# A change to a kernel

A Trainium2 kernel in Tile. Each change is traced through the code before it is run; then its result is given, and at the end why.

## The inputs

From the reference program:

~~~python
D_MODEL = 1024
BATCH = 1
SEQ = 256
DEPTH = 2
N_MIXERS = 2
N_HEADS = 16
HEAD_DIM = D_MODEL // N_HEADS
MOBA_BLOCK = 256
MOBA_TOPK = 3
Q_CHUNK = 32
ROPE_THETA = 10000.0
CONV_WIDTH = 3
D_FF = 2816
RMS_EPS = 1e-6
NEG_INF = -1e30
N_CONV_LAYERS = (DEPTH + 1) // 2
N_ATTN_LAYERS = DEPTH // 2
DEPTH_2 = 1
HEAD_DIM_2 = 64
Q_BLOCK = 128
EPS = 1e-6
NEG = -1e30
FORCE_SCORE = 1e4
SB_HEADS = 8
SB_W = SB_HEADS * HEAD_DIM_2
NSA_HEADS = 8
NSA_GROUPS = 2
NSA_HPG = NSA_HEADS // NSA_GROUPS
NSA_W = NSA_HEADS * HEAD_DIM_2
NSA_KV_W = NSA_GROUPS * HEAD_DIM_2
CMP_LEN = 32
CMP_STRIDE = 16
SEL_BLOCK = 64
SEL_TOPN = 4
WINDOW = 256
HGRN_HEADS = 4
HGRN_DK = 128
HGRN_DV = 128
HGRN_K_W = HGRN_HEADS * HGRN_DK
HGRN_V_W = HGRN_HEADS * HGRN_DV
HGRN_CHUNK = 64
N_BRANCH = 3
IN_SPLITS = (SB_W, SB_W, SB_W, NSA_W, 6 * NSA_KV_W, 3 * NSA_HEADS, HGRN_K_W, HGRN_K_W, HGRN_V_W, HGRN_V_W, N_BRANCH * D_MODEL)
IN_WIDTH = sum(IN_SPLITS)
PEER_HEADS = 8
PEER_NKEYS = 128
PEER_TOPK = 16
def setup_inputs(seed=0):
    out = dict(first_inputs(seed))
    for name, value in second_inputs(seed + 1).items():
        if name != "x":
            out[name + "_2"] = value
    return out
def setup_inputs(seed=0):
    import zlib
    import numpy as np
    out = dict(_drawn_inputs(seed))
    spreads = {}
    factors = {'ffn_norm': 3.174,
     'norm_mix_2': 6.92,
     'norm_ffn_2': 64.0,
     'nsa_cmp_pe_2': 31.928,
     'hgrn_norm_2': 24.224,
     'norm_final_2': 8.1}
    for name, (base, spread) in spreads.items():
        noise = np.random.default_rng([zlib.crc32(name.encode()), seed]).standard_normal(out[name].shape)
        drawn = base * np.exp(spread * noise) if base else spread * noise
        out[name] = jnp.asarray(drawn.astype(out[name].dtype))
    for name, factor in factors.items():
        out[name] = (out[name] * factor).astype(out[name].dtype)
    return out
~~~

## The kernel

This version passes the check below. Parts that the changes do not touch are left out, as marked.

~~~python
from collections import deque
from contextlib import ExitStack
import numpy as np
import concourse.bass as bass
import concourse.tile as tile
from concourse import mybir
from concourse._compat import with_exitstack
F32 = mybir.dt.float32
F32R = mybir.dt.float32r
BF16 = mybir.dt.bfloat16
I32 = mybir.dt.int32
U32 = mybir.dt.uint32
# ... lines 13 to 16 left out
P = 128
T = 256
D = 1024
NK = D // P
# ... lines 21 to 28 left out
def _weights(inp):
# ... lines 30 to 32 left out
    def cols(w, name, order, per=8):
        kpb = 8 // per
# ... lines 35 to 52 left out
    qk = [np.concatenate([64 * (4 * a + h) + 32 * x + half for h in range(4)]) for a in range(4) for x in range(2)]
# ... lines 54 to 63 left out
    hq, hf, hi, hg = (c[2840 + 512 * i:2840 + 512 * (i + 1)] for i in range(4))
# ... lines 65 to 78 left out
    yield from rows(inp["peer_w_q_2"][0], "peer_q")
# ... lines 80 to 106 left out
def _constants():
# ... lines 108 to 115 left out
    put("ident", np.eye(P))
# ... lines 117 to 124 left out
    put("sb_one", -np.ones((P, P)))
# ... lines 126 to 173 left out
class Stream:
    def __init__(self, nc, w, names, raw, hl, ahead=2):
        self.nc, self.w, self.names, self.raw, self.hl = nc, w, names, raw, hl
# ... lines 177 to 181 left out
            t = self.raw.tile([P, D], F32, name="raw")
# ... lines 183 to 185 left out
    def _split(self, upto):
        nc = self.nc
        while self.n_split < min(upto, len(self.names)):
            b = self.n_split
            self._load(b + RAW)
            raw = self.r.pop(b)
            hi = self.hl.tile([P, D], F32R, name="hi")
            lo = self.hl.tile([P, D], F32R, name="lo")
            nc.scalar.activation(hi, raw, AF.Copy)
# ... lines 195 to 197 left out
    def get(self, name):
# ... lines 199 to 202 left out
        return self.s.pop(b)
class K:
# ... lines 205 to 229 left out
    def bank(self):
        return self.ps.tile([P, 512], F32, name="bank", tag="bank", bufs=8)
    def later(self, fn, cost, key=None):
        self.queue.append((fn, cost, key))
    def pop(self):
        fn, cost, key = self.queue.popleft()
        fn()
        self.done.add(key)
        return cost
    def need(self, key):
        while key not in self.done:
            self.credit -= self.pop()
    def pump(self, credit):
        self.credit = min(self.credit + credit, 2 * credit)
        while self.credit > 0:
            if self.queue:
                self.credit -= self.pop()
            elif self.fill:
                try:
                    self.credit -= next(self.fill[0])
                except StopIteration:
                    self.fill.pop(0)
# ... lines 252 to 256 left out
    def mm3(self, out, wh, wl, xh, xl, start, stop):
        mm = self.nc.tensor.matmul
        mm(out, wh, xh, start=start, stop=False, skip_group_check=True)
        mm(out, wh, xl, start=False, stop=False, skip_group_check=True)
        mm(out, wl, xh, start=False, stop=stop, skip_group_check=True)
    def lin(self, name, nm, nk, xh, xl, kpb=1, hooks=None, need=None, credit=1.45):
        acc = [self.bank() for _ in range((nm + 1) // 2)]
        outs = [acc[m // 2][:, (m % 2) * T:(m % 2 + 1) * T] for m in range(nm)]
        for kb in range(nk // kpb):
            hi, lo = self.W.get(name)
            for j in range(kpb):
                k = kb * kpb + j
                if need:
                    self.need(need(k))
                for m in range(nm):
                    c = slice((j * nm + m) * P, (j * nm + m + 1) * P)
                    self.mm3(outs[m], hi[:, c], lo[:, c], xh(k), xl(k), k == 0 and m % 2 == 0, k == nk - 1)
            if hooks and kb in hooks:
                hooks[kb]()
            self.pump(credit)
        return acc
    def lin_tok(self, name, xh, xl, w=512, nch=2, hooks=None, credit=1.45):
        acc = [[self.bank() for _ in range(nch)] for _ in range(2)]
        for k in range(NK):
            hi, lo = self.W.get(name)
            for tt in range(2):
                ts = slice(tt * P, (tt + 1) * P)
                for ch in range(nch):
                    c = slice(ch * 512, ch * 512 + w)
                    o = acc[tt][ch][:, :w]
                    mm = self.nc.tensor.matmul
                    mm(o, xh(k)[:, ts], hi[:, c], start=k == 0, stop=False, skip_group_check=True)
                    mm(o, xl(k)[:, ts], hi[:, c], start=False, stop=False, skip_group_check=True)
                    mm(o, xh(k)[:, ts], lo[:, c], start=False, stop=k == NK - 1, skip_group_check=True)
            if hooks and k in hooks:
                hooks[k]()
            self.pump(credit)
        return acc
    def split(self, hi, lo, src):
        self.nc.scalar.activation(hi, src, AF.Copy)
        self.nc.vector.tensor_tensor(lo, src, hi.bitcast(F32), ALU.subtract)
    def residual(self, acc, g, hl=True, xh=None, xl=None):
        nc = self.nc
        xh, xl = (self.xh, self.xl) if xh is None else (xh, xl)
        sq = self.sq = self.sqp.tile([P, NK, T], F32, name="sq")
        self.serial += 1
        serial = self.serial
        def one(m):
# ... lines 305 to 307 left out
            if hl:
                nc.scalar.activation(xh[:, m], x, AF.Copy, scale=g[:, m:m + 1])
                nc.vector.scalar_tensor_tensor(xl[:, m], x, g[:, m:m + 1], xh[:, m].bitcast(F32), ALU.mult, ALU.subtract)
            nc.scalar.activation(sq[:, m], x, AF.Square)
        for m in range(NK):
            self.later(lambda m=m: one(m), 0.75, ("x", m, serial))
        return lambda k: ("x", k, serial)
    def rstd(self, sq=None, pool=None, width=D, cols=T, tag="rstd"):
        nc = self.nc
        mm = nc.tensor.matmul
        n = cols // P
        if sq is None:
            self.need(("x", NK - 1, self.serial))
            s = self.small.tile([P, cols], F32, name="ssum")
            nc.vector.tensor_reduce(s, self.sq.rearrange("p m t -> p t m"), AX.X, ALU.add)
            sq = [s]
        b = self.bank()
        for t in range(n):
            for m, s in enumerate(sq):
                mm(b[:, t:t + 1], s[:, t * P:(t + 1) * P], self.ones[:, 0:1], start=t == 0 and m == 0, stop=m == len(sq) - 1, skip_group_check=True)
        v = self.small.tile([P, 8], F32, name="rs_v")[:, :n]
        w = self.small.tile([P, 8], F32, name="rs_w")[:, :n]
        r = (pool or self.small).tile([P, 8], F32, name=tag + "_t")[:, :n]
        nc.scalar.activation(w, b[:, :n], AF.Sqrt, bias=self.eps, scale=1.0 / width)
        nc.vector.tensor_scalar(v, b[:, :n], 1.0 / width, EPS, ALU.mult, ALU.add)
        nc.vector.reciprocal(r, w)
        nc.vector.tensor_tensor(v, v, r, ALU.mult)
        nc.vector.tensor_tensor(v, v, r, ALU.mult)
# ... lines 336 to 350 stand in the diff
        raw = ctx.enter_context(tc.tile_pool(name="raw", bufs=RAW, reuse_waits="tile"))
        hl = ctx.enter_context(tc.tile_pool(name="hl", bufs=3, reuse_waits="tile"))
        self.ps = ctx.enter_context(tc.tile_pool(name="ps", bufs=1, space=PSUM))
        self.pp = pp
        self.x = pp.tile([P, NK, T], F32, name="x")
# ... lines 356 to 363 left out
        self.ident = self.con_load(pp, "ident")
        self.ones = pp.tile([P, P], F32, name="ones")
        nc.gpsimd.memset(self.ones, 1.0)
        self.eps = pp.tile([P, 1], F32, name="eps")
        nc.gpsimd.memset(self.eps, EPS)
        self.xh = pp.tile([P, NK, T], F32R, name="xh")
        self.xl = pp.tile([P, NK, T], F32R, name="xl")
        with ExitStack() as c1:
            self.small = c1.enter_context(tc.tile_pool(name="small", bufs=2, reuse_waits="tile"))
            self.sqp = c1.enter_context(tc.tile_pool(name="sqp", bufs=1, reuse_waits="tile"))
            need = self.residual(None, self.vec("mix0"))
            acc = self.short_conv(need)
            need = self.residual(acc, self.vec("ffn0"))
            acc = self.ffn("fw0", need)
            need = self.residual(acc, self.vec("mix1"))
            acc = self.moba(need)
            need = self.residual(acc, self.vec("ffn1"))
            acc = self.ffn("fw1", need)
            acc = self.hybrid(acc)
        self.peer(acc)
    def short_conv(self, need):
        nc, tc = self.nc, self.tc
        xh, xl = (lambda k: self.xh[:, k]), (lambda k: self.xl[:, k])
        with ExitStack() as c:
            p = c.enter_context(tc.tile_pool(name="sc", bufs=1, reuse_waits="tile"))
            p2 = c.enter_context(tc.tile_pool(name="sc2", bufs=2, reuse_waits="tile"))
            taps = self.taps(p, "scw")
            cv = p.tile([P, NK, T + 2], F32, name="cv")
            nc.vector.memset(cv[:, :, 0:2], 0.0)
            y = p.tile([P, NK, T], F32, name="y")
            yh = p.tile([P, NK, T], F32R, name="yh")
# ... lines 395 to 401 stand in the diff
                cs = p2.tile([P, T], F32, name="cs")
                nc.vector.tensor_tensor(cs, b[:, :T], st["r2"], ALU.mult)
                nc.vector.tensor_tensor(cv[:, j, 2:], b[:, T:], cs, ALU.mult)
                w = [taps[:, t * NK + j:t * NK + j + 1] for t in range(3)]
                nc.scalar.activation(y[:, j], cv[:, j, 2:T + 2], AF.Copy, scale=w[2])
                nc.vector.scalar_tensor_tensor(y[:, j], cv[:, j, 1:T + 1], w[1], y[:, j], ALU.mult, ALU.add)
                nc.vector.scalar_tensor_tensor(y[:, j], cv[:, j, 0:T], w[0], y[:, j], ALU.mult, ALU.add)
            def gate(j, b):
                t = p2.tile([P, T], F32, name="t")
                nc.vector.tensor_tensor(t, b, st["r"], ALU.mult)
# ... lines 412 to 418 stand in the diff
            for j in range(NK):
                self.later(lambda j=j, b=acc[j // 2][:, (j % 2) * T:(j % 2 + 1) * T]: gate(j, b), 1.1, ("y", j))
            return self.lin("sc_out", 8, NK, lambda k: yh[:, k], lambda k: yl[:, k], need=lambda k: ("y", k))
    def ffn(self, fw, need):
        nc, tc = self.nc, self.tc
        xh, xl = (lambda k: self.xh[:, k]), (lambda k: self.xl[:, k])
        with ExitStack() as c:
            p = c.enter_context(tc.tile_pool(name="ff", bufs=1, reuse_waits="tile"))
            p2 = c.enter_context(tc.tile_pool(name="ff2", bufs=3, reuse_waits="tile"))
            NE = 8
            taps = self.taps(p, fw)
            ee = [p.tile([P, 2, T + 2], F32, name=f"e{i}") for i in range(NE)]
            for e in ee:
                nc.gpsimd.memset(e[:, :, 0:2], 0.0)
            ah = p.tile([P, NFF, T], F32R, name="ah")
            al = p.tile([P, NFF, T], F32R, name="al")
# ... lines 435 to 441 stand in the diff
            def conv(j, a):
                e = ee[j % NE]
                if a == 0:
                    ys[j] = p2.tile([P, 2, T], F32, name="y")
                y = ys[j]
                w = [taps[:, o:o + 1] for o in ((t * 2 + a) * NFF + j for t in range(3))]
                nc.scalar.activation(y[:, a], e[:, a, 2:], AF.Copy, scale=w[2])
# ... lines 449 to 452 left out
            def act(j):
                y = ys.pop(j)
                s = p2.tile([P, T], F32, name="s")
                nc.vector.tensor_tensor(s, y[:, 0], y[:, 1], ALU.mult)
# ... lines 457 to 463 stand in the diff
                    j = 4 * g + q
                    for a in range(2):
                        self.later(lambda j=j, a=a: conv(j, a), 0.8)
                    self.later(lambda j=j: act(j), 0.67, (fw, j))
            return self.lin("down", 8, NFF, lambda k: ah[:, k], lambda k: al[:, k], need=lambda k: (fw, k))
    def moba(self, need):
        nc, tc = self.nc, self.tc
        xh, xl = (lambda k: self.xh[:, k]), (lambda k: self.xl[:, k])
        H = 16
        with ExitStack() as c:
            p = c.enter_context(tc.tile_pool(name="mo", bufs=1, reuse_waits="tile"))
            p2 = c.enter_context(tc.tile_pool(name="mo2", bufs=2, reuse_waits="tile"))
# ... lines 476 to 479 left out
            k = p.tile([P, 4, 2, T], F32, name="k")
            v = p.tile([P, 2, D], F32, name="v")
            pt = p.tile([P, H, 384], F32, name="pt")
            oh = p.tile([P, NK, T], F32R, name="oh")
# ... lines 484 to 490 stand in the diff
            def rope(dst, a, b, cs, sn):
                ps = b.rearrange("p (x t) -> p x t", x=2)
                t1 = p2.tile([P, 2, T], F32, name="t1")
                t2 = p2.tile([P, 2, T], F32, name="t2")
                nc.vector.tensor_tensor(t1, ps, st[cs][:, None, :].to_broadcast([P, 2, T]), ALU.mult)
                nc.vector.tensor_tensor(t2, ps, st[sn][:, None, :].to_broadcast([P, 2, T]), ALU.mult)
                nc.vector.tensor_tensor(dst[:, a, 0], t1[:, 0], t2[:, 1], ALU.subtract)
                nc.vector.tensor_tensor(dst[:, a, 1], t1[:, 1], t2[:, 0], ALU.add)
            def scores(h):
                b = self.bank()
# ... lines 501 to 503 left out
                for o, qs, ke in ((b[:, 0:128], slice(0, 128), 128), (b[:, 128:384], slice(128, 256), 256)):
                    for x in range(2):
                        nc.tensor.matmul(o, qa[:, x, qs], ka[:, x, 0:ke], start=first, stop=x == 1, skip_group_check=True,
                                         tile_position=(rs.start, 0))
                        first = False
                return self.softmax_neg(p2, b, causal[:, 128:], causal)
            def transposes(h, pr):
                b = self.bank()
                for i in range(3):
                    nc.tensor.transpose(b[:, i * P:(i + 1) * P], pr[:, i * P:(i + 1) * P], self.ident)
                nc.scalar.activation(pt[:, h], b[:, :384], AF.Copy)
            def heads():
                pr = {}
                for h in range(H + 2):
                    if h < H:
                        self.need(("rope", h // 8))
                        pr[h] = scores(h)
                    if h >= 2:
# ... lines 522 to 528 stand in the diff
                    else:
                        self.later(lambda a=2 * g + i - 2, b=acc[i]: rope(k, a, b, "ck", "sk"), 1.9)
                self.later(lambda: None, 0, ("rope", g))
                if g == 0:
                    self.fill.append(heads())
            acc = self.lin_tok("v", xh, xl)
            for tt in range(2):
                for ch in range(2):
                    nc.scalar.activation(v[:, tt, ch * 512:(ch + 1) * 512], acc[tt][ch], AF.Copy, scale=st["rt"][:, tt:tt + 1])
            self.drain()
            for t in range(NK):
                if t % 2 == 0:
                    b = self.bank()
                o = b[:, (t % 2) * T:(t % 2 + 1) * T]
                for a in range(2):
# ... lines 544 to 546 left out
                    nc.tensor.matmul(oo, v[:, 0, hs], pt[:, h, 0:256], start=t % 2 == 0, stop=False, skip_group_check=True,
                                     tile_position=(0, 64 * a))
                    nc.tensor.matmul(oo[:, 128:], v[:, 1, hs], pt[:, h, 256:384], start=False, stop=True, skip_group_check=True,
# ... lines 550 to 552 left out
            return self.lin("o", 8, NK, lambda k: oh[:, k], lambda k: ol[:, k])
    def softmax_neg(self, pool, b, m0, m1, gate=None):
        nc = self.nc
        t = pool.tile([P, 384], F32, name="sm_t")
        st = pool.tile([P, 4], F32, name="sm_s")
        for i, (cs, m) in enumerate(((slice(0, 128), m0), (slice(128, 384), m1))):
            nc.vector.tensor_tensor_reduce(t[:, cs], b[:, cs], m, 1.0, 3e38, ALU.add, ALU.min, st[:, i:i + 1])
            nc.scalar.activation(t[:, cs], t[:, cs], AF.Exp, bias=st[:, i:i + 1], scale=-1.0, accum_out=st[:, 2 + i:3 + i])
        r = pool.tile([P, 2], F32, name="sm_r")
        nc.vector.reciprocal(r, st[:, 2:4])
# ... lines 563 to 567 left out
    def hybrid(self, acc):
        nc, tc = self.nc, self.tc
        xh, xl = (lambda k: self.xh[:, k]), (lambda k: self.xl[:, k])
        with ExitStack() as c:
            p = c.enter_context(tc.tile_pool(name="hy", bufs=1, reuse_waits="tile"))
            g = p.tile([P, NK], F32, name="g12")
            nc.vector.tensor_tensor(g, self.vec("final1"), self.vec("mix2"), ALU.mult)
# ... lines 575 to 581 stand in the diff
                        x = self.x[:, m]
                        nc.vector.scalar_tensor_tensor(x, x, self.vec("final1", m), st["r1"], ALU.mult, ALU.mult)
# ... lines 584 to 591 stand in the diff
                nc.vector.tensor_scalar(st["r8"], st["r"], 0.125, None, ALU.mult)
                st["rm8"] = p.tile([P, T], F32, name="r12m8")
                nc.vector.tensor_scalar(st["rm8"], st["r"], -0.125, None, ALU.mult)
                st["rt"] = p.tile([P, 2], F32, name="rt12")
                nc.vector.tensor_tensor(st["rt"], rt, st["r1t"], ALU.mult)
            def evac(dst, acc, r):
                self.later(lambda: nc.vector.tensor_tensor(dst, acc.rearrange("p (a t) -> p a t", a=2),
                                                           st[r][:, None, :].to_broadcast([P, 2, T]), ALU.mult), 0.6)
            def evac_tok(dst, acc, w=512):
                for tt in range(2):
                    self.later(lambda tt=tt: nc.scalar.activation(dst[:, tt], acc[tt][:, :w], AF.Copy, scale=st["rt"][:, tt:tt + 1]), 0.5)
            def fill(gen):
# ... lines 604 to 615 stand in the diff
            for i in range(4):
                evac((hf, hq)[i // 2][:, 2 * (i % 2):2 * (i % 2) + 2], acc[i], "r")
            self.later(lambda: self.hgrn_gates(p, hf, hq, hk), 3.0)
            acc = self.lin_tok("sbv_hi", xh, xl)
            sb_v = ps.tile([P, 2, 512], F32, name="sb_v")
# ... lines 621 to 624 left out
            fill(self.stick_breaking(sb_q, sb_k, sb_v, ob["sb"], psb))
            acc = self.lin("nsa", 8, NK, xh, xl)
# ... lines 627 to 629 left out
            evac(ns_q[:, 0:2], acc[0], "rm8")
            evac(ns_q[:, 2:4], acc[1], "rm8")
            evac(ns_k, acc[2], "r")
            evac(ns_c, acc[3], "r")
            hgg = p.tile([P, 4, T], F32, name="hgg")
            ns_v = p.tile([P, 2, 280], F32, name="ns_v")
            ga = [self.bank() for _ in range(2)]
            ta = [self.bank() for _ in range(2)]
            for k in range(NK):
                hi, lo = self.W.get("mix")
                for m in range(4):
                    cs = slice(m * P, (m + 1) * P)
                    self.mm3(ga[m // 2][:, (m % 2) * T:(m % 2 + 1) * T], hi[:, cs], lo[:, cs], xh(k), xl(k), k == 0 and m % 2 == 0, k == NK - 1)
                for tt in range(2):
                    ts = slice(tt * P, (tt + 1) * P)
                    o, cs = ta[tt][:, :280], slice(512, 792)
                    nc.tensor.matmul(o, xh(k)[:, ts], hi[:, cs], start=k == 0, stop=False, skip_group_check=True)
                    nc.tensor.matmul(o, xl(k)[:, ts], hi[:, cs], start=False, stop=False, skip_group_check=True)
                    nc.tensor.matmul(o, xh(k)[:, ts], lo[:, cs], start=False, stop=k == NK - 1, skip_group_check=True)
                self.pump(1.45)
            for i in range(2):
                evac(hgg[:, 2 * i:2 * i + 2], ga[i], "r")
            evac_tok(ns_v, ta, 280)
            gate = p.tile([P, 2, 24], F32, name="gate")
            def gates():
                nc.scalar.activation(gate, ns_v[:, :, 256:280], AF.Sigmoid)
                sg = self.sqp.tile([P, 4, T], F32, name="hsg", tag="sq")
# ... lines 657 to 660 left out
            self.later(gates, 1.5)
# ... lines 662 to 664 left out
            for b in range(3):
                acc = self.lin("merge", 8, NK, xh, xl, credit=2.3)
                for i in range(4):
                    evac(gm[:, 8 * b + 2 * i:8 * b + 2 * i + 2], acc[i], "r")
# ... lines 669 to 673 left out
            def merge(b, i, acc):
# ... lines 675 to 679 left out
                if b == 2:
                    self.split(self.xh[:, 2 * i:2 * i + 2], self.xl[:, 2 * i:2 * i + 2], s)
            order = ("sb", "nsa", "hg")
            def part(b, i):
                o = 4 * (b % 2) + 2 * i
                self.split(self.xh[:, o:o + 2], self.xl[:, o:o + 2], ob[order[b]][:, 2 * i:2 * i + 2])
            for i in range(2):
                self.later(lambda i=i: part(0, i), 0.6, ("part", 0, i))
            for b, n in enumerate(order):
                if b < 2:
                    for i in range(2):
                        self.later(lambda i=i, b=b + 1: part(b, i), 0.6, ("part", b + 1, i))
                o = 4 * (b % 2)
                acc = self.lin("w_" + n, 8, 4, lambda k: self.xh[:, o + k], lambda k: self.xl[:, o + k], need=lambda k: ("part", b, k // 2))
                for i in range(4):
                    self.later(lambda b=b, i=i, a=acc[i]: merge(b, i, a), 1.2 if b else 0.6, ("m", b, i))
            acc = self.lin("w_out", 8, NK, xh, xl, need=lambda k: ("m", 2, k // 2))
# ... lines 697 to 703 left out
                    try:
                        yield next(g)
                    except StopIteration:
                        gens.remove(g)
    def stick_breaking(self, q, k, v, ov, done):
# ... lines 709 to 715 stand in the diff
            one = self.con_load(p, "sb_one")
            mm = nc.tensor.matmul
            def part1(h):
                rs = slice(64 * (h % 2), 64 * (h % 2) + 64)
                qa, ka = q[rs, h // 2], k[rs, h // 2]
                z = self.bank()
                mm(z[:, 0:256], ka[:, 0:128], qa, start=True, stop=False, skip_group_check=True, tile_position=(rs.start, 0))
                mm(z[:, 256:384], ka[:, 128:256], qa[:, 128:256], start=False, stop=False, skip_group_check=True, tile_position=(rs.start, 0))
                e = p2.tile([P, 384], F32, name="sb_e")
# ... lines 725 to 727 left out
                sp = p2.tile([P, 3, P], F32, name="sb_sp")
# ... lines 729 to 731 left out
            def part2(h, z, sp):
                mm(z[:, 0:256], tri, sp[:, 0:2], start=False, stop=False, skip_group_check=True)
                mm(z[:, 128:256], one, sp[:, 2], start=False, stop=True, skip_group_check=True)
                mm(z[:, 256:384], tri, sp[:, 2], start=False, stop=True, skip_group_check=True)
                a = p2.tile([P, 384], F32, name="sb_a")
                nc.vector.tensor_tensor(a, z[:, :384], madd, ALU.add)
                nc.scalar.activation(a, a, AF.Exp)
                return a
            def part3(h, a):
                if h % 4 == 0:
                    self.sb_o = self.bank()
                o = self.sb_o[64 * (h % 2):64 * (h % 2) + 64, (h // 2 % 2) * T:(h // 2 % 2 + 1) * T]
                hs = slice(64 * h, 64 * h + 64)
                mm(o, v[:, 0, hs], a[:, 0:256], start=h // 2 % 2 == 0, stop=False, skip_group_check=True, tile_position=(0, 64 * (h % 2)))
                mm(o[:, 128:], v[:, 1, hs], a[:, 256:384], start=False, stop=True, skip_group_check=True, tile_position=(0, 64 * (h % 2)))
                if h % 4 == 3:
# ... lines 748 to 760 stand in the diff
        nc, tc = self.nc, self.tc
        mm = nc.tensor.matmul
        if True:
            p = c.enter_context(tc.tile_pool(name="ns", bufs=1, reuse_waits="tile"))
            p2 = c.enter_context(tc.tile_pool(name="ns2", bufs=2, reuse_waits="tile"))
# ... lines 766 to 775 left out
            for i in range(2):
# ... lines 777 to 781 left out
                b = self.bank()
                for l in range(32):
                    for g in range(2):
                        gs = slice(64 * g, 64 * g + 64)
                        mm(b[gs, 0:15], wc[gs, l], xpe[gs, l], start=l == 0, stop=l == 31, skip_group_check=True, tile_position=(64 * g, 64 * g))
# ... lines 787 to 792 left out
            b = self.bank()
            nc.tensor.transpose(b[:, :P], vrep.rearrange("p a c -> p (a c)"), self.ident)
# ... lines 795 to 799 left out
            for g in range(2):
                gs = slice(64 * g, 64 * g + 64)
                b = self.bank()[:, :T]
                for tt in range(2):
                    for i in range(4):
                        o = tt * P + 32 * i
                        mm(b[:, o:o + 32], q[gs, i, tt * P:(tt + 1) * P], kc[gs], start=tt + i == 0, stop=True, skip_group_check=True,
# ... lines 807 to 820 left out
            b = self.bank()
            for g in range(2):
                for tt in range(2):
                    nc.tensor.transpose(b[:, (2 * g + tt) * P:(2 * g + tt + 1) * P], pc[:, tt, g * P:(g + 1) * P], self.ident)
# ... lines 825 to 827 left out
            def load_bias(h):
                t = p2.tile([P, 256], F32, name="alibi")
# ... lines 830 to 832 left out
            def scores(h, br, al):
# ... lines 834 to 836 left out
                b = self.bank()
                mm(b[:, 0:128], qa[:, 0:128], ka[:, 0:128], start=True, stop=True, skip_group_check=True, tile_position=(64 * g, 0))
                mm(b[:, 128:384], qa[:, 128:256], ka, start=False, stop=True, skip_group_check=True, tile_position=(64 * g, 0))
                return self.softmax_neg(p2, b, al[:, 128:], al, gate=gate[:, :, 3 * h + 1 + br])
            def transposes(pr):
                b = self.bank()
                for i in range(3):
                    nc.tensor.transpose(b[:, i * P:(i + 1) * P], pr[:, i * P:(i + 1) * P], self.ident)
                pt = p2.tile([P, 384], F32, name="ptn")
                nc.scalar.activation(pt, b[:, :384], AF.Copy)
                return pt
            def pv(h, br, pt):
                g, i = h // 4, h % 4
                gs = slice(64 * g, 64 * g + 64)
                if br == 0 and g == 0 and i % 2 == 0:
                    self.ns_o = self.bank()
                o = self.ns_o[gs, (i % 2) * T:(i % 2 + 1) * T]
                vs = slice(128 * br + 64 * g, 128 * br + 64 * g + 64)
                mm(o, v[:, 0, vs], pt[:, 0:256], start=br == 0 and i % 2 == 0, stop=False, skip_group_check=True, tile_position=(0, 64 * g))
                mm(o[:, 128:], v[:, 1, vs], pt[:, 256:384], start=False, stop=False, skip_group_check=True, tile_position=(0, 64 * g))
                if br == 1:
                    cs = slice(32 * i, 32 * i + 32)
                    mm(o, vc[cs, gs], pcT[cs, g], start=False, stop=True, skip_group_check=True, tile_position=(32 * i, 64 * g))
                    if g == 1 and i % 2 == 1:
                        nc.vector.tensor_copy(ov[:, i - 1:i + 1], self.ns_o.rearrange("p (a t) -> p a t", a=2))
            s1, s2, al = {}, {}, {}
            for n in range(len(units) + 2):
                if n < len(units):
# ... lines 865 to 867 left out
                    s1[n] = scores(h, br, al[h])
                if 0 <= n - 1 < len(units):
                    s2[n - 1] = transposes(s1.pop(n - 1))
                if n >= 2:
                    pv(*units[n - 2], s2.pop(n - 2))
                yield 0.7
    def hgrn_gates(self, p, hf, hq, hk):
# ... lines 875 to 883 left out
        sg = self.sqp.tile([P, 4, T], F32, name="hsg", tag="sq")
# ... lines 885 to 892 left out
    def hgrn(self, c, q, k, lf, iv, gg, ov):
        nc, tc = self.nc, self.tc
        mm = nc.tensor.matmul
        if True:
            p = c.enter_context(tc.tile_pool(name="hg", bufs=1, reuse_waits="tile"))
# ... lines 898 to 901 left out
            for tt in range(2):
                b = self.bank()
                for h in range(4):
                    nc.tensor.transpose(b[:, h * P:(h + 1) * P], lf[:, h, tt * P:(tt + 1) * P], self.ident)
                self.split(lfh[:, tt], lfl[:, tt], b.rearrange("p (h k) -> p h k", h=4))
            yield 1.2
            osq = self.sqp.tile([P, 4 * T], F32, name="osq", tag="sq")
            x = p.tile([P, 8, 2, P], F32, name="hx")
            at = p.tile([P, 3, P], F32, name="hat")
            def front(h):
                for tt in range(2):
                    for l4 in range(2):
                        b = self.bank()
                        for n, lf in enumerate((lfh, lfl)):
                            if l4 == 0:
                                mm(b[:, 0:128], lf[:, tt, h], lev[:, tt * P:(tt + 1) * P], start=n == 0, stop=n == 1, skip_group_check=True)
                                mm(b[:, 128:512], lf[:, tt, h], lev[:, 256:640], start=False, stop=n == 1, skip_group_check=True)
                            else:
                                mm(b, lf[:, tt, h], lev[:, 640:1152], start=n == 0, stop=n == 1, skip_group_check=True)
# ... lines 921 to 931 left out
            def back(h):
                nc.gpsimd.memset(at, 0.0)
                for l in range(1, 9):
                    if l % 2:
                        b = self.bank().rearrange("p (l a t) -> p l a t", l=2, a=2)
                    for tt in range(2):
# ... lines 938 to 940 left out
                        if l < 8:
                            mm(o, x[:, l, tt], x[:, l, tt], start=first, stop=True, skip_group_check=True)
                        else:
                            mm(o, k[:, h, ts], q[:, h, ts], start=first, stop=True, skip_group_check=True)
# ... lines 945 to 948 left out
                b = self.bank()
                mm(b[:, :P], x[:, 0, 0], x[:, 0, 1], start=True, stop=True, skip_group_check=True)
                nc.vector.tensor_copy(at[:, 1], b[:, :P])
                yield 1.5
                b = self.bank()[:, :T]
                mm(b, iv[:, 0, h * P:(h + 1) * P], at[:, 0:2], start=True, stop=False, skip_group_check=True)
                mm(b[:, 128:], iv[:, 1, h * P:(h + 1) * P], at[:, 2], start=False, stop=True, skip_group_check=True)
                nc.scalar.activation(osq[:, h * T:(h + 1) * T], b, AF.Square)
                nc.vector.tensor_copy(ov[:, h], b)
                yield 0.4
            for h in range(4):
# ... lines 960 to 966 stand in the diff
    def peer(self, acc):
        nc, tc = self.nc, self.tc
        mm = nc.tensor.matmul
        HALF = P // 2
        with ExitStack() as c:
            pk = c.enter_context(tc.tile_pool(name="pk", bufs=1, reuse_waits="tile"))
# ... lines 973 to 979 left out
            hp0 = c.enter_context(tc.tile_pool(name="h0", bufs=1, reuse_waits="tile"))
            H[0] = hp0.tile([P, HALF, T], F32, name="H0")
            def u_phase(half, credit):
                for i in range(HALF):
                    if i % 2 == 0:
                        b = self.bank()
                    hi, lo = self.W.get("u")
                    o = b[:, (i % 2) * T:(i % 2 + 1) * T]
                    for k in range(NK):
                        if half == 0 and i == 0:
                            self.need(("h", k))
                        cs = slice(k * P, (k + 1) * P)
                        self.mm3(o, hi[:, cs], lo[:, cs], self.xh[:, k], self.xl[:, k], k == 0 and i % 2 == 0, k == NK - 1)
# ... lines 993 to 995 left out
            with ExitStack() as c2:
                rp = c2.enter_context(tc.tile_pool(name="rp", bufs=1, reuse_waits="tile"))
                self.small = self.sqp = rp
                qh = rp.tile([P, NK, T], F32R, name="qh")
                ql = rp.tile([P, NK, T], F32R, name="ql")
                qT = rp.tile([P, NK, T], F32, name="qT")
                sk = rp.tile([P, P], F32, name="sk")
                nc.gpsimd.dma_start(sk, self.a["sk"])
                g = self.vec("ffn2")
# ... lines 1005 to 1019 stand in the diff
                        st["r"][:, None, :].to_broadcast([P, 2, T]), ALU.mult), 0.6)
                self.later(lambda: self.fill.append(self.routing(qT, sk, ri, rj, rg)), 0)
                u_phase(0, 1.5)
                self.drain()
            hp1 = c.enter_context(tc.tile_pool(name="h1", bufs=1, reuse_waits="tile"))
            H[1] = hp1.tile([P, HALF, T], F32, name="H1")
            with ExitStack() as c3:
                gp = c3.enter_context(tc.tile_pool(name="gp", bufs=2, reuse_waits="tile"))
# ... lines 1028 to 1031 left out
                acc = [self.bank() for _ in range(4)]
                def parts(i):
                    s = i // 2 % 4 * 2
                    self.split(self.xh[:, s:s + 2], self.xl[:, s:s + 2], H[i // HALF][:, i % HALF:i % HALF + 2])
                parts(0)
                for i in range(P):
# ... lines 1038 to 1043 left out
                    for m in range(NK):
                        cs = slice(m * P, (m + 1) * P)
                        self.mm3(acc[m // 2][:, (m % 2) * T:(m % 2 + 1) * T], hi[:, cs], lo[:, cs], self.xh[:, s], self.xl[:, s],
                                 i == 0 and m % 2 == 0, i == P - 1)
                    self.pump(1.5)
        with ExitStack() as c:
# ... lines 1050 to 1056 stand in the diff
                if m % 2:
                    nc.sync.dma_start(self.out[:, m - 1:m + 1], y[:, m - 1:m + 1])
    def routing(self, qT, sk, ri, rj, rg):
        nc, tc = self.nc, self.tc
        mm = nc.tensor.matmul
        with ExitStack() as c:
            p = c.enter_context(tc.tile_pool(name="ro", bufs=1, reuse_waits="tile"))
            p2 = c.enter_context(tc.tile_pool(name="ro2", bufs=2, reuse_waits="tile"))
# ... lines 1065 to 1072 left out
            for tt in range(2):
                s = p2.tile([P, 8, 2, P], F32, name="ps_s")
                val = p.tile([P, 8, 2, 16], F32, name="val")
                idx = p.tile([P, 8, 2, 16], U32, name="idx")
                for a in range(2):
                    for h4 in range(2):
                        b = self.bank()
                        for h in range(4):
                            mm(b[:, h * P:(h + 1) * P], qT[64 * a:64 * a + 64, 4 * h4 + h, tt * P:(tt + 1) * P], sk[64 * a:64 * a + 64],
                               start=h == 0, stop=True, skip_group_check=True, tile_position=(64 * a, 0))
                        nc.scalar.activation(s[:, 4 * h4:4 * h4 + 4, a], b.rearrange("p (h k) -> p h k", h=4), AF.Copy)
# ... lines 1084 to 1159 left out
                b = self.bank()
                for n, t in enumerate((key[:, 0], key[:, 1], best)):
                    nc.tensor.transpose(b[:, n * P:(n + 1) * P], t.rearrange("p h s -> p (h s)"), self.ident)
# ... lines 1163 to 1172 left out
    def gates(self, pool, H, half, ri, rj, rg, iota):
# ... lines 1174 to 1176 left out
        for t8 in range(T // 8 + 1):
            if t8 < T // 8:
                ts = slice(8 * t8, 8 * t8 + 8)
                oj = pool.tile([P, 2, P, 4], BF16, name="oj")
                oi = pool.tile([P, 2, HALF, 4], BF16, name="oi", bufs=1)
# ... lines 1182 to 1189 left out
            if t8 < T // 8:
                b = self.bank().rearrange("p (t i) -> p t i", t=8)
                for t in range(8):
                    for n in range(3):
                        nc.tensor.matmul(b[:, t], oj[:, t // 4, :, t % 4], gi[:, n, t // 4, :, t % 4], start=t + n == 0, stop=n == 2, skip_group_check=True)
# ... lines 1195 to 1215 left out
~~~

## The check

Each version is built for the chip and then run in the instruction-level simulator with its race detector on. The run must end, and the outputs must be finite and agree with the reference within bounds. A version can fail by a data race, a semaphore race, a deadlock, NaN or inf, wrong values, a read of memory that it has not written, or a refusal by the build. The simulator fills memory that was never written with NaN and refuses most reads of bytes that still belong to an earlier tile. Tile gives a tile its slot at its first write; tiles of one tag take their slots in the order in which the code first writes them, while other ready work may be reordered; a deadlock over slots is found when the kernel is built.

## Change 1, to the kernel above

~~~diff
--- before.py
+++ after.py
@@ -336,15 +336,16 @@
         nc.vector.tensor_scalar(v, v, -0.5, 1.5, ALU.mult, ALU.add)
         nc.vector.tensor_tensor(r, r, v, ALU.mult)
         out = (pool or self.small).tile([P, cols], F32, name=tag)
-        for h in range(0, n, 4):
-            b = self.bank()
-            for t in range(h, min(h + 4, n)):
-                d = self.small.tile([P, P], F32, name="rs_d")
-                nc.vector.tensor_scalar(d, self.ident, r[:, t:t + 1], None, ALU.mult)
-                mm(b[:, (t - h) * P:(t - h + 1) * P], self.ones, d, start=t == h, stop=True, skip_group_check=True)
-            c = min(512, cols - h * P)
-            nc.scalar.activation(out[:, h * P:h * P + c], b[:, :c], AF.Copy)
-        return out, r
+        def spread():
+            for h in range(0, n, 4):
+                b = self.bank()
+                for t in range(h, min(h + 4, n)):
+                    d = self.small.tile([P, P], F32, name="rs_d")
+                    nc.vector.tensor_scalar(d, self.ident, r[:, t:t + 1], None, ALU.mult)
+                    mm(b[:, (t - h) * P:(t - h + 1) * P], self.ones, d, start=t == h, stop=True, skip_group_check=True)
+                c = min(512, cols - h * P)
+                nc.scalar.activation(out[:, h * P:h * P + c], b[:, :c], AF.Copy)
+        return out, r, spread
     def run(self):
         nc, tc, ctx = self.nc, self.tc, self.ctx
         pp = ctx.enter_context(tc.tile_pool(name="pp", bufs=1, reuse_waits="tile"))
@@ -395,7 +396,9 @@
             yl = p.tile([P, NK, T], F32R, name="yl")
             st = {}
             def stats():
-                st["r"], _ = self.rstd()
+                st["r"], _, st["spread"] = self.rstd()
+            def spread():
+                st["spread"]()
                 st["r2"] = self.small.tile([P, T], F32, name="r2")
                 nc.vector.tensor_tensor(st["r2"], st["r"], st["r"], ALU.mult)
             def conv(j, b):
@@ -412,7 +415,7 @@
                 nc.vector.tensor_tensor(y[:, j], t, y[:, j], ALU.mult)
                 self.split(yh[:, j], yl[:, j], y[:, j])
             for g in range(2):
-                acc = self.lin("sc_in", 8, NK, xh, xl, need=need, hooks={NK - 1: stats} if g == 0 else None)
+                acc = self.lin("sc_in", 8, NK, xh, xl, need=need, hooks={4: stats, 7: spread} if g == 0 else None)
                 for q in range(4):
                     self.later(lambda j=4 * g + q, b=acc[q]: conv(j, b), 1.5)
             acc = self.lin("sc_in", 8, NK, xh, xl)
@@ -435,7 +438,7 @@
             st = {}
             ys = {}
             def stats():
-                st["r"], _ = self.rstd()
+                st["r"], _, st["spread"] = self.rstd()
             def evac(j, b):
                 nc.vector.tensor_tensor(ee[j % NE][:, :, 2:], b.rearrange("p (a t) -> p a t", a=2),
                                         st["r"][:, None, :].to_broadcast([P, 2, T]), ALU.mult)
@@ -457,7 +460,7 @@
                 self.split(ah[:, j], al[:, j], s)
             for g in range(6):
                 n = 8 if g < 5 else 4
-                acc = self.lin("up" if n == 8 else "up4", n, NK, xh, xl, kpb=8 // n, need=need, hooks={NK - 1: stats} if g == 0 else None)
+                acc = self.lin("up" if n == 8 else "up4", n, NK, xh, xl, kpb=8 // n, need=need, hooks={4: stats, 7: lambda: st["spread"]()} if g == 0 else None)
                 for q in range(n // 2):
                     self.later(lambda j=4 * g + q, b=acc[q]: evac(j, b), 0.6)
                 for q in range(n // 2):
@@ -484,7 +487,10 @@
             ol = p.tile([P, NK, T], F32R, name="ol")
             st = {}
             def stats():
-                r, st["rt"] = self.rstd(pool=p, tag="mo_r")
+                st["r"], st["rt"], st["spread"] = self.rstd(pool=p, tag="mo_r")
+            def spread():
+                st["spread"]()
+                r = st["r"]
                 for nm, tab, s in (("cq", cos, -0.125), ("sq", sin, -0.125), ("ck", cos, 1.0), ("sk", sin, 1.0)):
                     st[nm] = p.tile([P, T], F32, name=nm)
                     nc.vector.scalar_tensor_tensor(st[nm], tab, s, r, ALU.mult, ALU.mult)
@@ -522,7 +528,7 @@
                         transposes(h - 2, pr.pop(h - 2))
                     yield 0.7
             for g in range(2):
-                acc = self.lin("qk", 8, NK, xh, xl, need=need, hooks={NK - 1: stats} if g == 0 else None)
+                acc = self.lin("qk", 8, NK, xh, xl, need=need, hooks={4: stats, 7: spread} if g == 0 else None)
                 for i in (0, 2, 1, 3):
                     if i < 2:
                         self.later(lambda a=2 * g + i, b=acc[i]: rope(q, a, b, "cq", "sq"), 1.9)
@@ -575,7 +581,9 @@
             need = self.residual(acc, g)
             st = {}
             def stats1():
-                st["r1"], st["r1t"] = self.rstd(tag="r1")
+                st["r1"], st["r1t"], st["spread"] = self.rstd(tag="r1")
+            def spread1():
+                st["spread"]()
                 self.serial += 1
                 for m in range(NK):
                     def one(m=m):
@@ -584,8 +592,11 @@
                         nc.scalar.activation(self.sq[:, m], x, AF.Square)
                     self.later(one, 0.4, ("x", m, self.serial))
             def stats2():
-                r, rt = self.rstd(tag="r2")
+                st["r2"], st["r2t"], st["spread"] = self.rstd(tag="r2")
                 self.dump("xf", self.x)
+            def spread2():
+                st["spread"]()
+                r, rt = st["r2"], st["r2t"]
                 st["r"] = p.tile([P, T], F32, name="r12")
                 nc.vector.tensor_tensor(st["r"], r, st["r1"], ALU.mult)
                 st["r8"] = p.tile([P, T], F32, name="r128")
@@ -604,12 +615,15 @@
                 self.later(lambda: self.fill.append(gen), 0)
             psb = ExitStack()
             ps = psb.enter_context(tc.tile_pool(name="psb", bufs=1, reuse_waits="tile"))
-            acc = self.lin("sbqk", 8, NK, xh, xl, need=need, hooks={2: stats1, 7: stats2})
+            acc = self.lin("sbqk", 8, NK, xh, xl, need=need, hooks={2: stats1, 4: spread1, 7: lambda: self.later(stats2, 0.5)})
             sb_q = ps.tile([P, 4, T], F32, name="sb_q")
             sb_k = ps.tile([P, 4, T], F32, name="sb_k")
-            for i in range(4):
-                evac((sb_q, sb_k)[i // 2][:, 2 * (i % 2):2 * (i % 2) + 2], acc[i], "r8" if i < 2 else "r")
-            acc = self.lin("hfq", 8, NK, xh, xl)
+            sbacc = acc
+            def sb_evac():
+                spread2()
+                for i in range(4):
+                    evac((sb_q, sb_k)[i // 2][:, 2 * (i % 2):2 * (i % 2) + 2], sbacc[i], "r8" if i < 2 else "r")
+            acc = self.lin("hfq", 8, NK, xh, xl, hooks={1: sb_evac})
             hf = p.tile([P, 4, T], F32, name="hf")
             hq = p.tile([P, 4, T], F32, name="hq")
             hk = p.tile([P, 4, T], F32, name="hk")
@@ -709,7 +723,7 @@
         nc, tc = self.nc, self.tc
         with ExitStack() as c:
             p = c.enter_context(tc.tile_pool(name="sb", bufs=1, reuse_waits="tile"))
-            p2 = c.enter_context(tc.tile_pool(name="sb2", bufs=2, reuse_waits="tile"))
+            p2 = c.enter_context(tc.tile_pool(name="sb2", bufs=3, reuse_waits="tile"))
             m01 = self.con_load(p, "sb_m01")
             madd = self.con_load(p, "sb_add")
             tri = self.con_load(p, "sb_tri")
@@ -748,13 +762,13 @@
                     t = h // 4 * 2
                     nc.vector.tensor_copy(ov[:, t:t + 2], self.sb_o.rearrange("p (a t) -> p a t", a=2))
             s1, s2 = {}, {}
-            for h in range(10):
+            for h in range(12):
                 if h < 8:
                     s1[h] = part1(h)
-                if 0 <= h - 1 < 8:
-                    s2[h - 1] = part2(h - 1, *s1.pop(h - 1))
                 if 0 <= h - 2 < 8:
-                    part3(h - 2, s2.pop(h - 2))
+                    s2[h - 2] = part2(h - 2, *s1.pop(h - 2))
+                if 0 <= h - 4 < 8:
+                    part3(h - 4, s2.pop(h - 4))
                 yield 0.9
         done.close()
     def nsa(self, c, q, k, xc, v, gate, ov):
@@ -960,7 +974,10 @@
                 yield from front(h)
                 yield from back(h)
             self.dump("o_hg", ov)
-            r, _ = self.rstd([osq], p, P, 4 * T, "hr")
+            r, _, spread = self.rstd([osq], p, P, 4 * T, "hr")
+            yield 0.3
+            yield 0.0
+            spread()
             nc.vector.tensor_tensor(gg, gg, r.rearrange("p (h t) -> p h t", h=4), ALU.mult)
             nc.vector.tensor_tensor(ov, ov, gg, ALU.mult)
             yield 3.0
@@ -1005,15 +1022,17 @@
                 need = self.residual(acc, g, xh=qh, xl=ql)
                 st = {}
                 def stats():
-                    st["r"], _ = self.rstd()
+                    st["r"], _, st["spread"] = self.rstd()
                     self.dump("x2a", self.x)
+                def spread():
+                    st["spread"]()
                     for m in range(NK):
                         def one(m=m):
                             t = self.sq[:, m]
                             nc.vector.scalar_tensor_tensor(t, self.x[:, m], g[:, m:m + 1], st["r"], ALU.mult, ALU.mult)
                             self.split(self.xh[:, m], self.xl[:, m], t)
                         self.later(one, 0.75, ("h", m))
-                acc = self.lin("peer_q", 8, NK, lambda k: qh[:, k], lambda k: ql[:, k], need=need, hooks={3: stats})
+                acc = self.lin("peer_q", 8, NK, lambda k: qh[:, k], lambda k: ql[:, k], need=need, hooks={2: stats, 5: spread})
                 for i in range(4):
                     self.later(lambda i=i, b=acc[i]: nc.vector.tensor_tensor(
                         qT[:, 2 * i:2 * i + 2], b.rearrange("p (a t) -> p a t", a=2),
@@ -1050,7 +1069,8 @@
             self.small = self.sqp = c.enter_context(tc.tile_pool(name="fin", bufs=1, reuse_waits="tile"))
             need = self.residual(acc, None, hl=False)
             need and self.need(need(NK - 1))
-            r, _ = self.rstd([self.sq[:, m] for m in range(NK)])
+            r, _, spread = self.rstd([self.sq[:, m] for m in range(NK)])
+            spread()
             y = self.small.tile([P, NK, T], F32, name="y")
             for m in range(NK):
                 nc.vector.scalar_tensor_tensor(y[:, m], self.x[:, m], self.vec("final2", m), r, ALU.mult, ALU.mult)
~~~

### Trace

1. Hunks in diff order.
- `rstd`: the broadcast (`bank()`, `rs_d` tiles, copy into `out`) becomes a closure `spread`, and three values are returned.
- `short_conv`: sums at hook 4, broadcast and `r2` at hook 7 of the first `sc_in`.
- `ffn`: sums at 4, broadcast at 7.
- `moba`: the same, with the `cq`/`sq`/`ck`/`sk` tables in `spread`.
- `hybrid`: `stats1` at 2, `spread1` at 4, `stats2` queued at 7 of `sbqk`. `spread2` and the `sbqk` evacuations move to hook 1 of `hfq`. This touches tag `bank` (8 slots), `r12*`, `sb_q` and `sb_k`.
- `stick_breaking`: pool `sb2` goes from 2 to 3 bufs, the lags become 2 and 4, and the loop runs to 12.
- `hgrn`: two yields come between the sums and the broadcast.
- `peer`: hook 3 becomes hooks 2 and 5. The final stage calls `spread()` at once.

2. `rstd`. The closure captures `r`, `n`, `out`, `cols`, and `mm`. Its local `b` is separate from the outer `b`. Is `out` read before it is written? In the final stage `spread()` precedes the use of `r` in the `y` loop. In `short_conv`, `st["r"]` is first multiplied after `st["spread"]()`. The `ffn` readers `evac` are queued after the `lin` returns, so after hook 7. Each closes on program order, which gives Tile its dependency.

3. Early sums. At hook 4 `self.need(("x", NK - 1, self.serial))` pops the remaining `one(m)` entries, so `self.sq` is complete before the `tensor_reduce`. Those entries also finish the reads of the previous stage's four accumulators. Live banks are then 4 of the current `lin`, plus the sum bank, whose readers are the Sqrt activation and the `tensor_scalar`. Then comes one broadcast bank at hook 7, still inside the same `lin`, before the next group's four banks. The maximum is far enough below 8 for both to find slots. `short_conv`, `ffn` and `moba` close here.

4. `hybrid`, first half. `stats1` at `kb` 2 forces x0 to x7. `spread1` at 4 uses a bank while only the four `sbqk` accumulators are held. It raises `self.serial` and queues eight entries at 0.4. The squares overwrite `self.sq` after the reduction has read it, a write-after-read that Tile tracks. No fault.

5. Is `stats2` popped before `spread2`? With starting credit near 0 and residual cost 0.75, credit is about -0.05 after pump 0, -0.1 after pump 1, and -3.1 after the forced pops at hook 2. Pumps 2, 3 then give -1.65, -0.2. Pump 4 starts at 1.25 and pops four entries, pump 5 starts at 1.1 and pops three, and pump 6 pops the last. `later(stats2, 0.5)` at 7 meets positive credit and runs in that pump. So `st["spread"]` is the `r2` closure, `st["r2"]` exists, and the sum bank comes before `hfq`. That suspicion closes.

6. Banks across `sbqk` and `hfq`. `bank()` reads `tag="bank", bufs=8`. Both calls have `nm` = 8, so `(nm + 1) // 2` = 4 banks each.
- `sbqk` writes its four at k = 0. Their readers are the evacuations with `"r8"` or `"r"`.
- The old code ran `stats2` whole inside `sbqk` hook 7, so its broadcast bank was first written with 4 accumulators held.
- In the new code `hfq` starts with `acc = [self.bank() ...]`, and its trip kb = 0 writes `outs[0]` to `outs[7]`, which first-writes all four new banks. No `sbqk` bank has a finished reader set, because `sb_evac` has not issued the evacuations.
- Held: 4 + 4 = 8. The earlier sum and `r1` broadcast banks can be free, which is what lets these eight fit.

7. Trip kb = 1 of `hfq`. The matmuls go into the same four banks, then `hooks[1]()` runs `sb_evac`, and `spread2` calls `st["spread"]()`. With `cols` = 256, n = 2, the loop has one trip: `b = self.bank()`, then `mm(b[:, 0:128], self.ones, d, start=True...)`. This is a ninth bank.

8. Can any of the eight be released without it?
- An `sbqk` bank is released after `tensor_tensor(dst, acc..., st[r]...)`. `st["r"]` is `r * st["r1"]`, where `r` is the `out` that the activation copies from the ninth bank. `r8` is made from `st["r"]`. All four wait on the ninth bank.
- An `hfq` bank is released after its own `evac(..., acc[i], "r")`. That also reads `st["r"]`, so it waits on the ninth bank too.
Could the scheduler give the broadcast a slot before `hfq` takes the last four? Tiles of one tag are first written in code order, and the four `hfq` banks come first. Moving other ready work ahead does not help, since none of it frees one of the eight. The cycle is: broadcast matmul → slot → evacuation → `st["r"]` → broadcast copy → broadcast matmul. It depends on no timing.

9. Is eight truly the ceiling? The Trainium skill's PSUM page gives 8 banks of 2 KiB per partition, and `[P, 512]` F32 is 2048 bytes, exactly one bank. So there is no spare slot.

10. `stick_breaking`. At trip h = 4, part1(4) makes z4 and `sb_sp` 4 while 2 and 3 wait: three `sp` live against 3 bufs. part2(2) writes `sb_a` 2 with 0 and 1 held: three. part3(0) then frees 0. The last trip h = 11 gives part3(7), and `h - 2` = 7 was reached at trip 9, so all heads finish. z banks are three live at most, and `sb_o`, opened at trip 4, ends at trip 7 with products of z1 to z3 already allocated, so it does not lean on later banks. The growth of `sb2` is 384-float tiles: `sb_e`, `sb_sp`, `sb_a` add 1536 bytes each, 4608 in all. The full total cannot be formed, as many tiles are left out.

11. `hgrn`. `r` for 8 column groups uses `[P, 8]` in `p`, which persists over the yields. `spread` takes two banks in turn, each with a copy as its only reader. `out` is written before `r.rearrange` is read. Nothing found.

12. `peer`. `stats` at 2 forces x7, and `spread` at 5 queues the `("h", m)` entries before `qT` evacuations and before `u_phase` asks for them. `rs_d` in the one-buf pool `rp` is reused after its matmul. Nothing found.

13. Weighing. The only fault met is the bank cycle at `hfq` hook 1, certain on every schedule: eight accumulator banks all wait for a factor that needs a ninth. The forecast is a deadlock over PSUM slots, found at the build.

Verdict before the run: it deadlocks (chance of passing: 4 in 100).

### Result

The version deadlocked.

~~~text
DeadlockException: Deadlock detected!
Tile alibi_9579 (needed by I-9580, InstDMACopy from kernel.py::845) is waiting for a slot of tag 'alibi' (without tag= or offset=, a tile's tag is its name) of pool 'ns2' (bufs=2); all of that tag's slots are held by alibi_9294, alibi_9438.
Tile bank_7782 (needed by I-7785, InstMatmult from kernel.py::345) is waiting for a slot of tag 'bank' (without tag= or offset=, a tile's tag is its name) of pool 'ps' (bufs=8); all of that tag's slots are held by bank_7384, bank_7385, bank_7386, bank_7387, bank_7718, bank_7719, bank_7720, bank_7721.
Tile hi_8032 (needed by I-8034, InstActivation from kernel.py::194) is waiting for a slot of tag 'hi' (without tag= or offset=, a tile's tag is its name) of pool 'hl' (bufs=3); all of that tag's slots are held by hi_7924, hi_7954, hi_7991.
Tile raw_8048 (needed by I-8049, InstDMACopy from kernel.py::183) is waiting for a slot of tag 'raw' (without tag= or offset=, a tile's tag is its name) of pool 'raw' (bufs=4); all of that tag's slots are held by raw_7922, raw_7952, raw_7989, raw_8030.
If the tiles on a line above must be live at the same time, raise bufs= for their tag or give some of them another tag.
  line 1231, in kernel: with tile.TileContext(nc) as tc:
~~~

## Trying a fix

Steps 6 to 8 found this: `bank_7782`, needed by the `spread` matmul at line 345, is the ninth bank; `bank_7384` to `bank_7387` are `sbqk`, `bank_7718` to `bank_7721` are `hfq`. A repair must issue the broadcast before `hfq` opens, still apart from its sums.

~~~diff
--- before.py
+++ after.py
@@ -616,5 +616,5 @@
             psb = ExitStack()
             ps = psb.enter_context(tc.tile_pool(name="psb", bufs=1, reuse_waits="tile"))
-            acc = self.lin("sbqk", 8, NK, xh, xl, need=need, hooks={2: stats1, 4: spread1, 7: lambda: self.later(stats2, 0.5)})
+            acc = self.lin("sbqk", 8, NK, xh, xl, need=need, hooks={2: stats1, 4: spread1, 6: stats2})
             sb_q = ps.tile([P, 4, T], F32, name="sb_q")
             sb_k = ps.tile([P, 4, T], F32, name="sb_k")
@@ -624,5 +624,6 @@
                 for i in range(4):
                     evac((sb_q, sb_k)[i // 2][:, 2 * (i % 2):2 * (i % 2) + 2], sbacc[i], "r8" if i < 2 else "r")
-            acc = self.lin("hfq", 8, NK, xh, xl, hooks={1: sb_evac})
+            sb_evac()
+            acc = self.lin("hfq", 8, NK, xh, xl)
             hf = p.tile([P, 4, T], F32, name="hf")
             hq = p.tile([P, 4, T], F32, name="hq")
~~~

With `stats2` at hook 6, its `need` forces the remaining squares, and trip 7 separates sums from broadcast. `sb_evac` then takes a bank while only the four `sbqk` accumulators wait on `r12`; their evacuations no longer depend on `hfq`. The patch adds no tile. Remaining risk: the third buffer of `sb2` adds 4608 bytes per partition, whose total is not printed, and the longer lags of `stick_breaking` hold more banks, though their releases show no cycle. Chance of passing: 77 in 100.

The patched version passed the check.

The patch cures the fault for the check, though the patched version was not run on a chip. It gives up placing the second broadcast behind the first `hfq` matmuls; the sums now run at hook 6 of `sbqk`, one trip ahead of the broadcast, and the other splits stay. Other hunks were not tested alone. "A repair must issue the broadcast before `hfq` opens" is too strong: copying the `sbqk` sums out unscaled would also free banks.

## Why change 1 failed

The rule is the check's own: tiles of one tag are first written in code order, so a bank asked for after the `hfq` accumulators cannot go ahead of them. Before the change, `stats2` ran whole at hook 7 of `sbqk`, and its broadcast took a bank while only that call's four accumulators waited for the factor. The waits on `alibi`, `hi` and `raw` are likely knock-on.

On a chip. The build stops while the instructions are being ordered, so no program exists and nothing reaches a chip.

The trace in hindsight. Steps 6 to 8 decided it, and they hold. Step 5 assumed a starting credit near 0, which no printed line fixes; the patched version calls `stats2` straight from hook 6, so it no longer rests on that credit. It keeps the `sb2` depth of 3, the lags of 2 and 4 and the split hooks elsewhere, so its pass shows that these parts do not fail this check. Step 10 rightly left its space total open, since tiles there are left out.

To carry over. When a scale factor's computation is delayed past the start of the next accumulation, count the PSUM banks held by every accumulator that waits for that factor, and check that a slot remains for the bank the factor itself needs.
